# A change to a kernel

A Trainium2 kernel in raw Bass. Each change is traced through the code before it is run; then its result is given, and at the end why.

## The inputs

From the reference program:

~~~python
D_MODEL = 1024
BATCH = 1
SEQ = 1024
DEPTH = 2
N_A = max(1, DEPTH // 2)
N_B = DEPTH - N_A
D_CONV = D_MODEL
CONV_K = 3
N_HEADS = 16
HEAD_DIM = D_MODEL // N_HEADS
D_ATTN = N_HEADS * HEAD_DIM
Q_BLOCK = 128
EPS = 1e-6
DEPTH_2 = 1
HEAD_DIM_2 = 64
SWA_HEADS = 8
SWA_KV_HEADS = 2
SWA_GROUP = SWA_HEADS // SWA_KV_HEADS
WINDOW = 128
DIFF_HEADS = 4
DIFF_VDIM = 2 * HEAD_DIM_2
BLOCK = 128
D_FF = 2816
CONV_WIDTH = 3
RMS_EPS = 1e-6
NEG_INF = -1e30
SWA_Q = SWA_HEADS * HEAD_DIM_2
SWA_KV = SWA_KV_HEADS * HEAD_DIM_2
DIFF_QK = DIFF_HEADS * 2 * HEAD_DIM_2
DIFF_V = DIFF_HEADS * DIFF_VDIM
IN_COLS = SWA_Q + 2 * SWA_KV + 2 * DIFF_QK + DIFF_V + 2 * D_MODEL
_drawn_inputs = setup_inputs
def setup_inputs(seed=0):
    out = dict(first_inputs(seed))
    for name, value in second_inputs(seed + 1).items():
        if name != "x":
            out[name + "_2"] = value
    return out
def setup_inputs(seed=0):
    import zlib
    import numpy as np
    out = dict(_drawn_inputs(seed))
    spreads = {}
    factors = {'a_mod_b': 3.803,
     'a_norm_g': 3.612,
     'kv_mod_b': 8.0,
     'kv_norm_g': 8.0,
     'b_mod_b': 8.0,
     'b_norm_g': 8.0,
     'final_norm_g': 2.803,
     'norm1_g_2': 8.0,
     'swa_sinks_2': 200.0,
     'diff_subln_g_2': 45.981,
     'norm2_g_2': 8.0,
     'conv_b_2': 25.121,
     'final_g_2': 22.742}
    for name, (base, spread) in spreads.items():
        noise = np.random.default_rng([zlib.crc32(name.encode()), seed]).standard_normal(out[name].shape)
        drawn = base * np.exp(spread * noise) if base else spread * noise
        out[name] = __import__('jax').numpy.asarray(drawn.astype(out[name].dtype))
    for name, factor in factors.items():
        out[name] = (out[name] * factor).astype(out[name].dtype)
    return out
~~~

## The kernel

This version passes the check below. Parts that the changes do not touch are left out, as marked.

~~~python
from contextlib import ExitStack
import numpy as np
import concourse.bass as bass
from concourse import mybir
F32 = mybir.dt.float32
F32R = mybir.dt.float32r
ALU = mybir.AluOpType
ACT = mybir.ActivationFunctionType
AX_X = mybir.AxisListType.X
P = 128
T = 1024
D = 1024
KC = D // P
# ... lines 14 to 19 left out
MASKED = -1e30
# ... lines 21 to 26 left out
SWA_COL, KA_COL, VA_COL, QD_COL, KD_COL, VD_COL, GA_COL, GD_COL = 0, 512, 640, 768, 1280, 1792, 2304, 3328
QSCALE = DH ** -0.5
ROWS0 = [("c", 8), ("c_2", 8), ("a_mod_b", 24), ("a_norm_g", 8), ("a_conv_w", 24), ("kv_mod_b", 16),
# ... lines 30 to 36 left out
A_SHIFT, A_SCALE, A_GATE, KV_SHIFT, KV_SCALE, B_SHIFT, B_SCALE, B_GATE = range(8)
# ... lines 38 to 40 left out
FIRST_MODS = 2
def unit_list():
    def both(name, cols):
        return [(name, col, 0, KC, (0, 1)) for col in cols]
# ... lines 45 to 51 left out
    cols = ([SWA_COL + n * P for n in range(4)] + [QD_COL + n * P for n in range(4)] + [KA_COL]
            + [KD_COL + n * P for n in range(4)] + [VA_COL] + [VD_COL + n * P for n in range(4)]
            + [GA_COL + n * P for n in range(8)] + [GD_COL + n * P for n in range(8)])
    units += both("w_in_2", [cols[2], cols[3], cols[0], cols[1]] + cols[4:])
# ... lines 56 to 61 left out
UNITS = unit_list()
U_AIN = 0
U_AOUT = U_AIN + 4 * KC
U_KV = U_AOUT + 2 * KC
U_QZ = U_KV + 2 * KC
U_BOUT = U_QZ + 2 * KC
U_IN2 = U_BOUT + 2 * KC
# ... lines 69 to 76 left out
def in2_kind(u):
    return "parts" if u < U_IN2 + 13 else "value" if u < U_IN2 + 18 else "gate"
# ... lines 79 to 99 left out
QUADS = {U_KV: U_AOUT, U_IN2: U_BOUT, U_FFN: U_OUT2}
ASIDE = {u + i: i for u in QUADS for i in range(2)}
OPENING = (U_AIN + 2, U_AIN + 3)
ASIDE.update({u: u - OPENING[0] for u in OPENING})
# ... lines 104 to 117 stand in the diff
STICK_BANK = (0, 2, 0, 1, 2, 0, 2, 3)
STICK_BANK_BACK = (3, 2, 2, 3, 3, 2, 2, 3)
# ... lines 120 to 183 left out
        before = [used[b] for b in takes if used[b] is not None]
# ... lines 185 to 191 left out
def program(nc, a, out, known):
    names = {}
    ctx = ExitStack()
    with ctx:
        def sem(name):
            return ctx.enter_context(nc.semaphore(name))
        base = -(-nc.sbuf_base // 64) * 64
        KIB = 1024
        AT_X, AT_A, AT_B = base, base + 32 * KIB, base + 96 * KIB
        AT_W = base + 160 * KIB
        AT_M = AT_W + 24 * KIB
        AT_C = AT_M + 20 * KIB
        def at(name, offset, shape, dt=F32):
            return nc.alloc_sbuf_tensor_at(name, [P] + shape, dt, offset=offset)
# ... lines 206 to 213 left out
        ident = at("ident", AT_C, [P])
        ones = at("ones", AT_C + 512, [P])
        cols = at("cols", AT_C + 1024, [3 * P])
# ... lines 217 to 220 left out
        vec_rows = at("vec_rows", AT_A, [3, P])
        lam_rows = at("lam_rows", AT_A + 28 * KIB, [640])
# ... lines 223 to 229 left out
        xn = at("xn", AT_M, [2, HALF])
# ... lines 231 to 263 left out
        PS = ctx.enter_context(nc.psum_tensor("PS", [P, 8, HALF], F32))
# ... lines 265 to 280 left out
        def aside_place(u, part):
            return (0, 4 * ASIDE[u] + 2 * part) if u in OPENING else (part, 4 + 2 * ASIDE[u])
# ... lines 283 to 377 left out
                return opBf[:, 1, j % 2, HALF:T]
            return squares[:, j % 2, HALF:T]
# ... lines 380 to 385 stand in the diff
        w_in = [sem(f"w_in{s}") for s in range(2)]
        mod_in = [sem(f"mod_in{s}") for s in range(2)]
        x_out = sem("x_out")
        x_back = [sem(f"x_back{j}") for j in range(KC)]
        stored = [sem(f"stored{s}") for s in range(2)]
        v_stored = [sem(f"v_stored{s}") for s in range(2)]
        head_in = [sem(f"head_in{s}") for s in range(2)]
        value_in = [sem(f"value_in{s}") for s in range(2)]
        q_in = [sem(f"q_in{c}") for c in range(KC)]
        q_half = [[sem(f"q_half{c}_{hf}") for hf in range(2)] for c in range(4)]
        k_in, v_in = [[sem(f"k_in{s}_{hf}") for hf in range(2)] for s in range(3)], [sem(f"v_in{s}") for s in range(2)]
        row_gone = [sem(f"row_gone{s}") for s in range(4)]
        g_in = sem("g_in")
        x_half = [sem(f"x_half{hf}") for hf in range(2)]
        seven_in = [sem(f"seven_in{s}") for s in range(2)]
        in2_stored = [sem(f"in2_stored{row}") for row in range(2)]
        rstd_out, rstd_in, gates_in = sem("rstd_out"), sem("rstd_in"), sem("gates_in")
        gates_late = sem("gates_late")
        z_stored = [sem(f"z_stored{s}") for s in range(2)]
        z_chunk = [sem(f"z_chunk{k}") for k in range(KC)]
        z_group = {(0, 1): sem("z_group_a"), (0, 2): sem("z_group_b"), (1, 0): sem("z_group_c"), (1, 2): sem("z_group_d")}
        total = {}
        def now(s):
            return total.get(id(s), 0)
        def step(s, *name, by=1):
            total[id(s)] = now(s) + by
            if name:
                names[name] = now(s)
        def at(*name):
            return known.get(name, 0)
        def split_by(u):
            return dve_done if u in SPLIT_BY_DVE else pool_done
        def reader(u):
            if u < U_AOUT:
                return act_done if u % 4 in (0, 3) else dve_done
            if u >= U_FFN:
                return act_done if u % 2 == 0 else dve_done
            on_act = (range(U_KV + KC, U_QZ), range(U_QZ + KC, U_BOUT), range(U_IN2 + 13, U_BRANCH))
            return act_done if any(u in r for r in on_act) else dve_done
# ... lines 425 to 449 left out
        def second_loads(sp):
            def dup(slot, hf, rows, name, cols_of):
                for part in range(2):
                    for place in range(2):
                        sp.dma_start(keys[slot][part][place * DH:(place + 1) * DH, cols_of].bitcast(F32),
                                     k2_dram[part, rows, cols_of]).then_inc(k_in[slot][hf], 16)
                        step(k_in[slot][hf], *name, by=16)
# ... lines 457 to 469 left out
            def swa_keys_values(g):
# ... lines 471 to 473 left out
                for e in range(2):
# ... lines 475 to 477 left out
                    step(v_in[g], "v_in", "swa", g, by=16)
            def diff_value(j):
# ... lines 480 to 482 left out
                step(v_in[j % 2], "v_in", "diff", j, by=16)
            def queries(c):
                for e in range(2):
                    for part in range(2):
                        sp.dma_start(opA[part * DH:(part + 1) * DH, e, c, :].bitcast(F32),
                                     q2_dram[part, c * P + e * DH:c * P + (e + 1) * DH, :]).then_inc(q_in[c], 16)
                        step(q_in[c], "q_in", c, by=16)
            def query_half(c, e, hf):
                t = slice(hf * HALF, (hf + 1) * HALF)
                for part in range(2):
                    sp.dma_start(opA[part * DH:(part + 1) * DH, e, c, t].bitcast(F32),
                                 q2_dram[part, c * P + e * DH:c * P + (e + 1) * DH, t]).then_inc(q_half[c][hf], 16)
                    step(q_half[c][hf], "q_half", c, hf, by=16)
            def branch_weights(n):
                u = U_BRANCH + n
                for w, col0, row0, chunks, k0 in source(u):
                    src = w[row0:row0 + chunks * P, col0:col0 + P].rearrange("(k p) n -> p k n", p=P)
                    sp.dma_start(branch_raw(n)[:, k0:k0 + chunks, :], src).then_inc(w_in[u % 2], 16)
                    step(w_in[u % 2], "w_in", u, by=16)
# ... lines 502 to 528 left out
            for n in EARLY_GATES:
                sp.dma_start(gates[:, n, :], gate_dram[n]).then_inc(gates_in, 16)
                step(gates_in, "gates_in", by=16)
# ... lines 532 to 552 left out
        def stick_pe(pe):
# ... lines 554 to 607 left out
            pe.wait_ge(reader(U_BOUT - 1), at("free", U_BOUT - 1))
            pe.wait_ge(reader(U_BOUT - 2), at("free", U_BOUT - 2))
# ... lines 610 to 765 left out
        def stick_act(act):
            for n in range(STICK_ITEMS + OUT_LAG + 1):
                if n < STICK_ITEMS:
# ... lines 769 to 777 left out
                    act.activation(z, z, ACT.Sigmoid, scale=-1.0).then_inc(act_done, 1)
# ... lines 779 to 791 left out
        def second_act(act):
# ... lines 793 to 841 left out
            def factor(h):
                act.wait_ge(pe_done, at("sec_ss", h))
                r = half_tile(h)[:, 0, :]
                act.activation(r, PS[:, turn_bank(PLACE[None, h]), :], ACT.Ln, scale=1.0 / P).then_inc(act_done, 1)
                step(act_done, "sec_ln", h)
                act.wait_ge(act_done, at("sec_ln", h))
                act.activation(r, r, ACT.Exp, scale=-0.5).then_inc(act_done, 1)
# ... lines 849 to 873 left out
        def stick_dve(dve):
            def finish(j, hf, n):
                dve.wait_ge(pe_done, at("stick_v", n))
                dve.wait_ge(reader(U_BOUT - 1), at("free", U_BOUT - 1))
# ... lines 878 to 895 left out
        def second_dve(dve):
            def swa_probs(x):
# ... lines 898 to 907 left out
                for b in range(NQ):
                    k = slice(b * 2 * P, (b + 1) * 2 * P)
                    dve.tensor_tensor_reduce(out=prob[x % PROBS][:, k], in0=bias[:, hf, k],
                                             in1=banks(2 * (x % 2))[:, k], scale=1.0,
# ... lines 912 to 917 left out
            def diff_probs(x):
# ... lines 919 to 925 left out
                for m in (1, 0):
# ... lines 927 to 939 left out
                    dve.tensor_tensor_reduce(out=pair[(x - SWA_STEPS) % PAIRS][m][:, 0:w], in0=bias[:, 0, T - w:],
                                             in1=PS[:].rearrange("p b t -> p (b t)")[:, bank * HALF:bank * HALF + w],
                                             scale=1.0, scalar=-MASKED * 1e3, op0=ALU.add, op1=ALU.min,
# ... lines 943 to 1006 left out
        def _(sp):
            def vectors(t, rs):
                r = 0
                for n, many in rs:
# ... lines 1011 to 1013 left out
                    sp.dma_start(vec_rows[r:r + many, t, :], v).then_inc(vec_in[min(t, 1)], 16)
                    step(vec_in[min(t, 1)], "vec_in", min(t, 1), by=16)
                    r += many
            def first_mod(g, ks):
                name, part, _ = MODS[g]
                for kc in ks:
                    sp.dma_start(first_mods[g][:, kc, :], a[name][0, kc * P:(kc + 1) * P, part * D:(part + 1) * D]).then_inc(first_mod_in[g][kc], 16)
                    step(first_mod_in[g][kc], "first_mod_in", g, kc, by=16)
            def first_weights(u):
                for w, col0, row0, chunks, k0 in source(u):
                    src = w[row0:row0 + chunks * P, col0:col0 + P].rearrange("(k p) n -> p k n", p=P)
                    sp.dma_start(w_raw[:, u % 2, k0:k0 + chunks, :], src).then_inc(w_in[u % 2], 16)
                    step(w_in[u % 2], "w_in", u, by=16)
            vectors(0, ROWS0)
            for tb in range(NT):
                sp.dma_start(x_rows[:, tb, :], a["x"][0, tb * P:(tb + 1) * P, :]).then_inc(x_in[tb], 16)
                step(x_in[tb], "x_in", tb, by=16)
            first_mod(0, range(KC))
            first_weights(0)
            sp.wait_ge(dve_done, at("vec_zero"))
            vectors(1, ROWS1)
# ... lines 1035 to 1042 stand in the diff
                    kc, h = divmod(n % MOD_PIECES, 2)
                    w = a[name]
                    if len(w.shape) == 3:
                        w = w[0]
                    if n >= FIRST_PIECE + 2:
                        sp.wait_ge(dve_done, at("mod_step", n - 2))
                    else:
                        sp.wait_ge(pe_done, at("mod_sum", 1))
                    if n == EARLY_PIECES:
                        sp.wait_ge(pe_done, at("v_T", U_QZ - 1))
                    sp.dma_start(mod_raw[:, n % 2, :],
                                 w[kc * P:(kc + 1) * P, part * D + h * HALF:part * D + (h + 1) * HALF]).then_inc(mod_in[n % 2], 16)
                    step(mod_in[n % 2], "mod_in", n, by=16)
            def weights(u):
                if not (u < 2 or u - 2 in NO_UNIT):
                    sp.wait_ge(split_by(u - 2), at("split", u - 2))
                for n, (w, col0, row0, chunks, k0) in enumerate(source(u)):
                    src = w[row0:row0 + chunks * P, col0:col0 + P].rearrange("(k p) n -> p k n", p=P)
                    sp.dma_start(w_raw[:, u % 2, k0:k0 + chunks, :], src).then_inc(w_in[u % 2], 16)
                    step(w_in[u % 2], "w_in", u, by=16)
            def spill(n):
                sp.wait_ge(dve_done, at("x_free", n))
                sp.dma_start(x_dram, X[:].rearrange("p k t -> p (k t)")).then_inc(x_out, 16)
                step(x_out, "x_out", n, by=16)
            def reload(n):
# ... lines 1068 to 1072 left out
                for j in range(KC):
                    sp.dma_start(X[:, j, :], x_dram[:, j * T:(j + 1) * T]).then_inc(x_back[j], 16)
                    step(x_back[j], "x_back", n, j, by=16)
            def head_loads(h):
# ... lines 1077 to 1088 left out
                step(head_in[h % 2], "head_in", h, by=16)
                sp.dma_start(hin[lo_at, s, 0, :].bitcast(F32), k_dram[1, rows, :]).then_inc(head_in[h % 2], 16)
                step(head_in[h % 2], "head_in", h, by=16)
                for part in range(2):
                    for place in (hi_at, lo_at):
                        sp.dma_start(hin[place, s, 1 + part, :].bitcast(F32), q_dram[part, rows, :]).then_inc(head_in[h % 2], 16)
                        step(head_in[h % 2], "head_in", h, by=16)
# ... lines 1096 to 1100 left out
                step(value_in[h % 2], "value_in", h, by=16)
            def spill_half(q, hf):
# ... lines 1103 to 1105 left out
                step(x_half[hf], "x_half", q, hf, by=16)
            def reload_half_spilled(q, j):
# ... lines 1108 to 1114 left out
                step(x_back[j], "x_back", 2 if q == U_FFN else 1, j, by=16)
            def spill_rstd():
# ... lines 1117 to 1119 left out
                step(rstd_out, "rstd_out", by=16)
            def reload_rstd():
# ... lines 1122 to 1124 left out
                step(rstd_in, "rstd_in", by=16)
            def seven_load(q, i):
# ... lines 1127 to 1134 left out
                for row in range(2):
                    src = seven_columns(q, i, row)
                    sp.dma_start((w_raw, w_odd)[i % 2][:, row], src.rearrange("(k p) n -> p k n", p=P)).then_inc(seven_in[i % 2], 16)
                    step(seven_in[i % 2], "seven_in", q, i, by=16)
            def z_load(hf, g, k):
# ... lines 1140 to 1153 left out
                for part in range(2):
                    sp.dma_start(z_operand(hf, g, part, k).bitcast(F32), z_dram[f, part, :, hf * HALF:(hf + 1) * HALF]).then_inc(loaded, 16)
                    step(loaded, "z_in", hf, g, k, by=16)
            def row_gains():
                sp.wait_ge(pe_done, at("unit", down_unit(0, 1, KC - 1), 0))
                for e in range(2):
# ... lines 1160 to 1167 stand in the diff
                if u == U_QZ + 4:
                    spill(0)
                if u == U_BOUT + 2:
                    for h in range(HEADS):
                        head_loads(h)
                if u == U_BOUT + 3:
                    weights(u)
# ... lines 1175 to 1182 left out
                    for i in range(SEVENS[U_IN2]):
                        seven_load(U_IN2, i)
# ... lines 1185 to 1191 stand in the diff
                    for j in range(KC):
                        reload_half_spilled(U_IN2, j)
                if u == U_BRANCH + 5:
                    sp.wait_ge(pe_done, at("unit", U_BRANCH + 1, 1))
                    for n in LATE_GATES:
                        sp.dma_start(gates[:, n, :], gate_dram[n]).then_inc(gates_late, 16)
                        step(gates_late, "gates_late", by=16)
# ... lines 1199 to 1204 left out
                    sp.wait_ge(dve_done, at("seven_w", U_FFN, SEVENS[U_FFN] - 2, P4))
                    sp.wait_ge(pool_done, at("seven_sum", U_FFN, SEVENS[U_FFN] - 2, P3))
# ... lines 1207 to 1213 stand in the diff
                        z_load(0, 1, k)
                if U_DOWN + 6 <= u < U_DOWN + 9:
# ... lines 1216 to 1231 left out
                if u - 2 in MOD_AT:
                    mod_loads(MOD_AT[u - 2])
            for tb in range(NT):
                sp.wait_ge(dve_done, at("row_out", tb))
                sp.dma_start(out[0, tb * P:(tb + 1) * P, :], M[ROW_PLACES[tb % 4]][:]).then_inc(row_gone[tb % 4], 16)
                step(row_gone[tb % 4], "row_gone", tb, by=16)
# ... lines 1238 to 1240 left out
        def _(pool):
            pool.wait_ge(pool_done, now(pool_done))
            pool.memset(ident[:], 0.0).then_inc(pool_done, 1)
            step(pool_done)
            pool.wait_ge(pool_done, now(pool_done))
            pool.affine_select(out=ident[:], in_=ident[:], compare_op=ALU.not_equal, fill=1.0, base=0,
# ... lines 1247 to 1255 left out
            pool.tensor_scalar(eps_of[:], ident[:], P * EPS, None, ALU.mult).then_inc(pool_done, 1)
# ... lines 1257 to 1262 left out
            def split(u):
# ... lines 1264 to 1266 left out
                if u in OPENING:
# ... lines 1268 to 1274 left out
                if u not in AFTER_PAIR:
                    pool.wait_ge(w_in[u % 2], at("w_in", u))
                    if u - 2 in OPENING:
                        pool.wait_ge(pe_done, at("unit", u - 4, 1))
                    elif u >= 2 and u not in OPENING and u - 2 not in NO_UNIT and u - 2 not in AHEAD:
# ... lines 1280 to 1288 left out
            def stick_consts():
# ... lines 1290 to 1303 left out
                pool.tensor_copy(ident_r[:], ident[:]).then_inc(pool_done, 1)
# ... lines 1305 to 1314 left out
            def stick_pool():
                def finish(j, hf):
                    t = slice(hf * HALF, (hf + 1) * HALF)
                    pool.wait_ge(dve_done, at("stick_o", j, hf))
                    pool.wait_ge(pe_done, at("unit", U_BOUT - 1, 1))
# ... lines 1320 to 1423 left out
            def weight_sums(q, i):
                a11, a12, a21, a22 = (seven_raw(i, r, k) for r in range(2) for k in range(2))
                for which, in0, in1, op in ((P5, a21, a22, ALU.add), (P6, seven_sum(P5), a11, ALU.subtract),
# ... lines 1427 to 1432 left out
                    else:
                        pool.wait_ge(x_half[1], at("x_half", q, 1))
                        pool.wait_ge(dve_done, at("xn", NORM_OF[q], 2 * KC - 1))
# ... lines 1436 to 1438 left out
            for u in range(len(UNITS)):
                if u == U_BOUT:
# ... lines 1441 to 1449 left out
                if u == U_BOUT + 1:
                    stick_pool()
        @block.tensor
        def _(pe):
            def product(ps, hi_w, lo_w, rhs, chunks, k0, name, ready=None, hf=0):
                for k in range(chunks):
                    if ready is not None:
                        pe.wait_ge(pool_done if ready == "att" else dve_done, at("h_" + ready, k, hf))
# ... lines 1458 to 1462 left out
            def unit(u, op_in, ready=None, turned=None):
                s = u % 2
                halves = UNITS[u][4]
                pe.wait_ge(split_by(u), at("split", u))
                if u >= 2:
                    former = u - (4 if u - 2 in OPENING else 2)
                    pe.wait_ge(reader(former), at("free", former))
                for hf in halves:
                    rhs = lambda part, k: op_in[:, part, k, hf * HALF:(hf + 1) * HALF]
                    product(PS[:, bank(u, hf), :], w_hi[:, s], w_lo[:, s], rhs, UNITS[u][3], 0, ("unit", u, hf), ready, hf)
                    if len(halves) == 1:
# ... lines 1474 to 1482 stand in the diff
                    unit(u0 + i, op_in, None if i % KC else ready)
                    if i == KC:
                        for n in norms:
                            norm_sum(n, 0)
            def quad(u, op_in, ready, norms):
                for first, hf in ((0, 0), (2, 0), (2, 1), (0, 1)):
# ... lines 1489 to 1491 left out
                    if first == 0:
                        pe.wait_ge(dve_done, at("free", QUADS[u] + KC - 1 + KC * hf))
                    for k in range(KC):
                        pe.wait_ge(dve_done, at("h_" + ready, k, hf))
# ... lines 1496 to 1509 left out
            def pair(u, op_in, ready, turned=None):
                pe.wait_ge(pool_done, at("split", u))
                pe.wait_ge(pool_done, at("split", u + 1))
                if u >= 2:
                    pe.wait_ge(reader(u - 2), at("free", u - 2))
                if u >= 2:
                    pe.wait_ge(reader(u - 1), at("free", u - 1))
                for hf in range(2):
                    for k in range(KC):
                        pe.wait_ge(dve_done, at("h_" + ready, k, hf))
# ... lines 1520 to 1577 left out
            def turn_block(i, row):
                u, first = in2_unit(i, row), seven_bank(i, P1) + 2 * row
                pe.wait_ge(dve_done, at("block", U_IN2, i, 0, 1))
                for kb in range(NT):
                    ins = pe.transpose(PS[:, first + kb // 4, (kb % 4) * P:(kb % 4 + 1) * P],
                                       block_tile(U_IN2, i, row)[:, kb * P:(kb + 1) * P], ident[:])
# ... lines 1584 to 1620 left out
            def turn_row(tb):
# ... lines 1622 to 1624 left out
                for j in range(KC):
                    ins = pe.transpose(PS[:, row_bank(tb) + j // 4, (j % 4) * P:(j % 4 + 1) * P],
                                       X[:, j, tb * P:(tb + 1) * P], ident[:])
                ins.then_inc(pe_done, 1)
                step(pe_done, "row_T", tb)
            def mod_sum(g):
                to, acc = (PS[:, 7, 3 * P:4 * P], first_accs[1]) if g == 1 else (PS[:, 6, 0:P], mod_acc)
                if g < FIRST_MODS:
# ... lines 1633 to 1647 left out
            def opening(u, op_in, ready):
                for first, hf in ((0, 0), (2, 0), (0, 1), (2, 1)):
# ... lines 1650 to 1652 left out
                    if (first, hf) == (2, 0):
                        pe.wait_ge(act_done, at("rstd", ready, 1))
                        pe.wait_ge(dve_done, at("mod_out", 1))
                    for k in range(KC):
                        pe.wait_ge(dve_done, at("h_" + ready, k, hf))
# ... lines 1658 to 1666 left out
            pe.wait_ge(vec_in[0], at("vec_in", 0))
            pe.transpose(PS[:, 7, 0:P], vec_rows[:, 0, :], ident[:]).then_inc(pe_done, 1)
            step(pe_done, "vec_T")
            for n in range(2 * KC + 2):
                if n < 2 * KC:
# ... lines 1672 to 1676 left out
                    for b in range(4):
                        ins = pe.transpose(PS[:, n % 4, b * P:(b + 1) * P],
# ... lines 1679 to 1693 stand in the diff
            opening(U_AIN, opA, "a")
            for n in range(4, 4 * KC):
                unit(U_AIN + n, opA)
            by_half(U_AOUT, opB, "y", ("kv",))
# ... lines 1698 to 1704 left out
            by_half(U_BOUT, opA, "att", ("fin1", "n1"))
# ... lines 1706 to 1709 left out
            for n in range(KC):
# ... lines 1711 to 1713 left out
                if n >= 2:
                    pe.wait_ge(reader(u - 2), at("free", u - 2))
# ... lines 1716 to 1742 left out
        def _(act):
            def act_norm(n, hf):
                t = slice(hf * HALF, (hf + 1) * HALF)
                if n == "n1":
                    act.wait_ge(dve_done, at("mean_n1", hf))
                    act.wait_ge(act_done, now(act_done))
                    act.activation(M[3][:, t], M[3][:, t], ACT.Ln, bias=small[:, EPS_COL:EPS_COL + 1],
                                   scale=1.0 / D).then_inc(act_done, 1)
                    step(act_done)
                    act.wait_ge(act_done, now(act_done))
                    act.activation(M[3][:, t], M[3][:, t], ACT.Exp, scale=-0.5).then_inc(act_done, 1)
                    step(act_done, "rstd2", hf)
                else:
                    act.wait_ge(pe_done, at("norm_sum", n, hf))
                    act.wait_ge(act_done, now(act_done))
                    act.activation(M[1][:, t], PS[:, 4 + hf, :], ACT.Ln, bias=small[:, EPS_COL:EPS_COL + 1],
                                   scale=1.0 / D).then_inc(act_done, 1)
                    step(act_done)
                    act.wait_ge(act_done, now(act_done))
                    act.activation(M[1][:, t], M[1][:, t], ACT.Exp, scale=-0.5).then_inc(act_done, 1)
                    step(act_done, "rstd", n, hf)
            def act_v(u, x):
# ... lines 1765 to 1775 left out
                names[("free", u)] = names[("vt", u)]
# ... lines 1777 to 1783 left out
            def store_v(u, x, dst):
                act.wait_ge(act_done, at("v_hi", u))
                act.dma_start(dst, vplain[:, u % 2, 0, :]).then_inc(v_stored[u % 2], 16)
                step(v_stored[u % 2], "v_stored", u, by=16)
            def act_part(n, x, shift):
                hf, j = divmod(x, KC)
                s = x % 2
                act.wait_ge(dve_done, at("xn", n, x))
                act.wait_ge(act_done, now(act_done))
                act.activation(hn_of(n, x), xn[:, s, :], ACT.Identity, bias=mod[:, shift, j:j + 1],
                               scale=small[:, GS + j:GS + j + 1]).then_inc(act_done, 1)
                step(act_done, "hn", n, x)
                act.wait_ge(act_done, now(act_done))
                act.activation(opA[:, 0, j, hf * HALF:(hf + 1) * HALF], hn_of(n, x), ACT.Copy).then_inc(act_done, 1)
# ... lines 1798 to 1848 left out
            def square(n, j, hf):
# ... lines 1850 to 1862 left out
                if n == "fin1":
# ... lines 1864 to 1867 left out
                    act.activation(M[4][:, t], X[:, j, t], ACT.Square, scale=cols[:, c:c + 1]).then_inc(act_done, 1)
                    step(act_done, "sq", "n1", j, hf)
            act.wait_ge(dve_done, at("cols"))
            act.wait_ge(act_done, now(act_done))
            act.activation(small[:, SILU_C:SILU_C + 16], cols[:, 0:16], ACT.Silu).then_inc(act_done, 1)
# ... lines 1873 to 1887 left out
            for j in range(KC):
                u = U_AIN + 4 * j
# ... lines 1890 to 1898 left out
                names[("free", u)] = names[("cs", j, 1)]
# ... lines 1900 to 1905 left out
                names[("free", u + 3)] = names[("sz", j, 1)]
# ... lines 1907 to 1912 left out
            def weight_high(q, i, which):
# ... lines 1914 to 1923 left out
                else:
                    act.wait_ge(x_half[which == P3], at("x_half", q, int(which == P3)))
                    act.wait_ge(dve_done, at("xn", NORM_OF[q], 2 * KC - 1))
# ... lines 1927 to 1939 left out
            def snap(q, i, n):
# ... lines 1941 to 1945 left out
                elif n == 2 and q == U_IN2:
# ... lines 1947 to 1949 left out
                    elif in2_kind(u) == "parts" and i:
# ... lines 1951 to 1968 left out
            def in2_use(i, row):
# ... lines 1970 to 1987 left out
                else:
                    act.activation(in2_stage(row, 0), in2_halves(i, row), ACT.Copy, scale=in2_scale(in2_place(u))).then_inc(act_done, 1)
# ... lines 1990 to 2071 left out
            def act_hl(u, former, scale):
# ... lines 2073 to 2076 left out
                act.activation(stage[:, u % 2, 0, :], banks(bank(u, 0)), ACT.Copy, scale=scale).then_inc(act_done, 1)
# ... lines 2078 to 2147 left out
            def z_store(f):
                act.wait_ge(dve_done, at("fl", f, 1))
                act.wait_ge(act_done, at("fh", f, 1))
                for part in range(2):
                    src = opB[:, part, QK + 2 * (f % 2):QK + 2 * (f % 2) + 2, 0:HALF].bitcast(F32)
                    act.dma_start(z_dram[f, part].rearrange("p (h t) -> p h t", h=2), src).then_inc(z_stored[f % 2], 16)
                    step(z_stored[f % 2], "z_stored", f, by=16)
            def first_tap(f, hf):
# ... lines 2156 to 2161 left out
                act.activation(yt[:, hf, :], first_tile(f)[:, hf * HALF:(hf + 1) * HALF], ACT.Identity, bias=cols[:, b:b + 1],
                               scale=cols[:, w:w + 1]).then_inc(act_done, 1)
# ... lines 2164 to 2243 left out
            def column_rstd(hf):
# ... lines 2245 to 2247 left out
                act.activation(r, PS[:, 2 * hf, 0:NQ], ACT.Ln, bias=small[:, EPS_COL:EPS_COL + 1],
                               scale=1.0 / D).then_inc(act_done, 1)
                step(act_done)
                act.wait_ge(act_done, now(act_done))
                act.activation(r, r, ACT.Exp, scale=-0.5).then_inc(act_done, 1)
# ... lines 2253 to 2262 left out
        def _(dve):
# ... lines 2264 to 2282 left out
            def mod_unit(u):
                if u - 1 in MOD_SUM_IN:
                    mod_out(MOD_SUM_IN[u - 1])
                if u in MOD_AT:
                    mod_steps(MOD_AT[u])
            def mod_out(g):
# ... lines 2289 to 2293 left out
                dve.tensor_tensor(mod[:, g, :], sums, cols[:, b:b + KC], ALU.add).then_inc(dve_done, 1)
                step(dve_done, "mod_out", g)
            def gains(gname, scale):
                g = cols[:, C[gname]:C[gname] + KC]
                dve.wait_ge(dve_done, now(dve_done))
                dve.scalar_tensor_tensor(out=small[:, GS:GS + KC], in0=mod[:, scale, :], scalar=1.0, in1=g,
                                         op0=ALU.add, op1=ALU.mult).then_inc(dve_done, 1)
                step(dve_done)
            def sq_add(n, j, hf):
                t = slice(hf * HALF, (hf + 1) * HALF)
                slot = M[4][:, t] if n == "n1" else (M[0] if j % 2 == 0 else M[2])[:, t] if n == "a" else sq_slot(n, j)
                total = M[3] if n == "n1" else M[1]
                if j == 0:
                    dve.wait_ge(act_done, at("sq", n, j, hf))
# ... lines 2308 to 2331 left out
            def xn_part(n, x, dead):
                r = M[3] if n == "n1" else M[1]
                hf, j = divmod(x, KC)
                t = slice(hf * HALF, (hf + 1) * HALF)
                if not (n == "n1" or j):
                    dve.wait_ge(act_done, at("rstd", "kv" if n == "b" else n, hf))
                if n == "a" and x == 0:
                    dve.wait_ge(pe_done, at("norm_sum", "a", 1))
                if dead is not None and j == 0:
                    dve.wait_ge(pe_done, at("unit", dead[hf], hf))
                dve.wait_ge(dve_done, now(dve_done))
                dve.tensor_tensor(xn[:, x % 2, :], X[:, j, t], r[:, t], ALU.mult).then_inc(dve_done, 1)
                step(dve_done, "xn", n, x)
            def lo_part(n, x):
                hf, j = divmod(x, KC)
                t = slice(hf * HALF, (hf + 1) * HALF)
                dve.wait_ge(act_done, at("hi", n, x))
                dve.wait_ge(dve_done, now(dve_done))
                dve.tensor_tensor(opA[:, 1, j, t], hn_of(n, x), opA[:, 0, j, t].bitcast(F32),
# ... lines 2351 to 2360 stand in the diff
            def dve_split(u):
                raw, hi, lo = blocks(u)
                dve.wait_ge(act_done, at("w_hi", u))
# ... lines 2364 to 2366 left out
            def half_stage(n, q, gate, back, norms, gname, scale, dead):
# ... lines 2368 to 2371 left out
                for i in range(2 * KC):
                    hf, j = divmod(i, KC)
                    if n == "kv":
                        mod_unit(u0 + i)
# ... lines 2376 to 2380 left out
                    if i == KC:
                        gains(gname, scale)
                        if n == "n1":
                            c = C["final_norm_g"]
                            dve.wait_ge(dve_done, now(dve_done))
                            dve.tensor_tensor(small[:, GS:GS + KC], small[:, GS:GS + KC], cols[:, c:c + KC], ALU.mult).then_inc(dve_done, 1)
# ... lines 2387 to 2392 left out
                    if KC < i < 2 * KC - 1:
                        xn_part(n, j - 1, dead)
                adds(KC - 1, 1)
                xn_part(n, KC - 2, dead)
                xn_part(n, KC - 1, dead)
# ... lines 2398 to 2403 left out
                for x in range(KC, 2 * KC + 1):
                    if x < 2 * KC:
                        xn_part(n, x, dead)
# ... lines 2407 to 2409 left out
            dve.memset(vec_rows[:, 1:3, :], 0.0).then_inc(dve_done, 1)
# ... lines 2411 to 2413 left out
            dve.tensor_copy(cols[:, 0:P], PS[:, 7, 0:P]).then_inc(dve_done, 1)
            step(dve_done, "cols")
            def first_steps(g, ks):
                for kc in ks:
                    src = SILU_C + 8 * MODS[g][2] + kc
                    c = small[:, src:src + 1]
                    acc = first_accs[g]
                    dve.wait_ge(first_mod_in[g][kc], at("first_mod_in", g, kc))
                    if kc == 0:
                        dve.wait_ge(act_done, at("silu_c"))
                        dve.wait_ge(dve_done, now(dve_done))
                        dve.tensor_scalar(acc[:], first_mods[g][:, kc, :], c, None, ALU.mult).then_inc(dve_done, 1)
                        step(dve_done, "first_step", g, kc)
                    else:
                        dve.wait_ge(dve_done, now(dve_done))
                        dve.scalar_tensor_tensor(out=acc[:], in0=first_mods[g][:, kc, :], scalar=c,
# ... lines 2430 to 2441 stand in the diff
                step(dve_done)
# ... lines 2443 to 2452 stand in the diff
                                     scalar=-LAM_INIT, in1=small[:, LAM + 2:LAM + 3], op0=ALU.add,
                                     op1=ALU.subtract).then_inc(dve_done, 1)
            step(dve_done)
# ... lines 2456 to 2459 left out
            dve.tensor_scalar(small[:, SUBG:SUBG + 1], cols[:, C["diff_subln_g_2"]:C["diff_subln_g_2"] + 1],
# ... lines 2461 to 2463 left out
            def conv(src, w, j, kc, hf, bias_col, name):
                t0 = hf * HALF
                b = None if bias_col is None else cols[:, bias_col:bias_col + 1]
                o = yt[:, hf, :]
                w_of = lambda tap: cols[:, w + tap * kc + j:w + tap * kc + j + 1]
# ... lines 2469 to 2476 left out
                for tap, back in ((1, 1), (0, 2)):
                    lo = max(0, back - t0)
                    dve.wait_ge(dve_done, now(dve_done))
                    dve.scalar_tensor_tensor(out=o[:, lo:], in0=src[:, t0 + lo - back:t0 + HALF - back],
                                             scalar=w_of(tap), in1=o[:, lo:], op0=ALU.mult, op1=ALU.add).then_inc(dve_done, 1)
# ... lines 2482 to 2489 stand in the diff
                    dve.wait_ge(act_done, at("cs", j, hf))
                    dve.wait_ge(dve_done, now(dve_done))
# ... lines 2492 to 2497 stand in the diff
                    conv(M[0], cw, j, KC, hf, None, None)
                mod_unit(u + 2)
                for hf in range(2):
# ... lines 2501 to 2505 left out
                names[("free", u + 2)] = did_free
                mod_unit(u + 3)
# ... lines 2508 to 2520 left out
            def residual(n, u, gate, j, hf, back=None):
# ... lines 2522 to 2531 left out
                names[("free", u)] = names[("x_new", n, j, hf)]
            half_stage("kv", U_KV, A_GATE, None, ("kv",), "kv_norm_g", KV_SCALE, (U_AOUT - 1, U_AOUT - 1))
            def hl_lo(u, scale):
                dve.wait_ge(act_done, at("hl_hi", u))
                dve.wait_ge(dve_done, now(dve_done))
                dve.scalar_tensor_tensor(out=stage[:, u % 2, 1, :], in0=banks(bank(u, 0)),
                                         scalar=scale, in1=stage[:, u % 2, 0, :].bitcast(F32), op0=ALU.mult,
                                         op1=ALU.subtract).then_inc(dve_done, 1)
                step(dve_done, "hl_lo", u)
                names[("free", u)] = names[("hl_lo", u)]
            for i in QUAD_ORDER + tuple(range(4, KC)):
                mod_unit(U_KV + i)
                hl_lo(U_KV + i, 1.0)
            mod_unit(U_KV + KC)
            mod_unit(U_KV + KC + 1)
            parts("b", "b_norm_g", B_SCALE, U_QZ - 1)
            names[("x_free", 0)] = now(dve_done)
            for n in range(KC):
                mod_unit(U_QZ + n)
                hl_lo(U_QZ + n, QSCALE)
            for n in range(KC, 2 * KC + 1):
                mod_unit(U_QZ + n)
            stick_dve(dve)
            half_stage("n1", U_IN2, B_GATE, 0, ("fin1", "n1"), "norm1_g_2", SCALE1, (U_BOUT + KC - 1, U_BOUT + 2 * KC - 1))
# ... lines 2556 to 2593 left out
            def in2_low(i, row):
                u = in2_unit(i, row)
                if in2_kind(u) != "parts":
# ... lines 2597 to 2646 left out
            def scale_x(n, gname, j, hf):
                t = slice(hf * HALF, (hf + 1) * HALF)
                c = C[gname] + j
# ... lines 2650 to 2838 left out
~~~

## The check

Each version is built for the chip and then run in the instruction-level simulator with its race detector on. The run must end, and the outputs must be finite and agree with the reference within bounds. A version can fail by a data race, a semaphore race, a deadlock, NaN or inf, wrong values, a read of memory that it has not written, or a refusal by the build. The simulator fills memory that was never written with NaN and refuses most reads of bytes that still belong to an earlier tile.

## Change 1, to the kernel above

~~~diff
--- before.py
+++ after.py
@@ -104,14 +104,14 @@
 SPLIT_BY_DVE = {v for u, u0 in QUADS.items() for v in list(range(u0 + 2, u0 + 2 * KC)) + list(range(u, u + 4))}
 UPPER = {u + i for u in QUADS for i in range(2, 6)} | set(OPENING)
 FIRST_PIECE = FIRST_MODS * MOD_PIECES
-MOD_AT = {u: range(FIRST_PIECE + 4 * u, FIRST_PIECE + 4 * u + 4) for u in range(U_AOUT)}
+MOD_AT = {u + (u >= 4): range(FIRST_PIECE + 4 * u, FIRST_PIECE + 4 * u + 4) for u in range(U_AOUT)}
 MOD_AT.update({U_KV + 4 + i: range(FIRST_PIECE + 4 * (U_AOUT + i), FIRST_PIECE + 4 * (U_AOUT + i) + 4) for i in range(4)})
 EARLY_PIECES = FIRST_PIECE + 4 * U_AOUT + MOD_PIECES
 for _g in range(3):
     for _i, (_a, _b) in enumerate(((0, 6), (6, 11), (11, 16))):
         MOD_AT[U_QZ + 6 + 3 * _g + _i] = range(EARLY_PIECES + 16 * _g + _a, EARLY_PIECES + 16 * _g + _b)
-MOD_SUM_IN = {U_AIN + 4 * j: FIRST_MODS + j - 1 for j in range(1, KC)}
-MOD_SUM_IN[U_AOUT + 1] = FIRST_MODS + KC - 1
+MOD_SUM_IN = {U_AIN + 4 * j + 1: FIRST_MODS + j - 1 for j in range(1, KC)}
+MOD_SUM_IN[U_AOUT + 2] = FIRST_MODS + KC - 1
 MOD_SUM_IN[U_KV + 8] = FIRST_MODS + KC
 MOD_SUM_IN.update({U_QZ + 9 + 3 * g: FIRST_MODS + KC + 1 + g for g in range(3)})
 STICK_ORDER = (6, 7, 0, 1, 4, 5, 2, 3)
@@ -380,6 +380,7 @@
         def banks(b):
             return PS[:, b:b + 2, :].rearrange("p b t -> p (b t)")
         pe_done, act_done, dve_done, pool_done = sem("pe_done"), sem("act_done"), sem("dve_done"), sem("pool_done")
+        lam_in = sem("lam_in")
         vec_in = [sem(f"vec_in{s}") for s in range(2)]
         first_mod_in = [[sem(f"first_mod_in{g}_{kc}") for kc in range(KC)] for g in range(FIRST_MODS)]
         x_in = [sem(f"x_in{tb}") for tb in range(NT)]
@@ -1035,8 +1036,8 @@
             vectors(2, ROWS2)
             sp.dma_start(small[:, SINK:SINK + 8], a["swa_sinks_2"].to_broadcast([P, 8])).then_inc(vec_in[1], 16)
             step(vec_in[1], "vec_in", 1, by=16)
-            sp.dma_start(lam_rows[:, 0:256], a["diff_lambda_2"].rearrange("o f d -> o (f d)").to_broadcast([P, 256])).then_inc(vec_in[1], 16)
-            step(vec_in[1], "vec_in", 1, by=16)
+            sp.dma_start(lam_rows[:, 0:256], a["diff_lambda_2"].rearrange("o f d -> o (f d)").to_broadcast([P, 256])).then_inc(lam_in, 16)
+            step(lam_in, "lam_in", by=16)
             def mod_loads(pieces):
                 for n in pieces:
                     name, part, _ = MODS[n // MOD_PIECES]
@@ -1160,8 +1161,8 @@
                     src = a["final_g_2"][e * HALF:(e + 1) * HALF].rearrange("(o d) -> o d", o=1)
                     sp.dma_start(g_rows[:, e, HALF:T], src.to_broadcast([P, HALF])).then_inc(g_in, 16)
                     step(g_in, "g_in", by=16)
+            first_mod(1, range(KC))
             first_weights(1)
-            first_mod(1, range(KC))
             weights(OPENING[0])
             weights(OPENING[1])
             for u in range(2, len(UNITS)):
@@ -1185,7 +1186,10 @@
                 if u in NO_UNIT or u in AHEAD:
                     continue
                 if u in OPENING:
-                    mod_loads(MOD_AT[u - 2])
+                    weights(u + 2)
+                    if u == OPENING[1]:
+                        for v in range(2):
+                            mod_loads(MOD_AT[v])
                     continue
                 if u == U_BRANCH + 3:
                     reload_rstd()
@@ -1207,7 +1211,7 @@
                 if u == U_DOWN + 2:
                     for k in range(KC):
                         z_load(0, 0, k)
-                if u != U_BOUT + 3:
+                if u != U_BOUT + 3 and u - 2 not in OPENING:
                     weights(u)
                 if U_DOWN + 2 <= u < U_DOWN + 6:
                     for k in range(2 * (u - U_DOWN - 2), 2 * (u - U_DOWN - 1)):
@@ -1474,9 +1478,9 @@
                         names[("unit", u, 1 - hf)] = names[("unit", u, hf)]
                     if turned is not None and hf == 0:
                         turn_v(pe, turned)
-                    if u in MOD_SUM_IN and hf == halves[0]:
-                        if u - 1 in OPENING:
-                            pe.wait_ge(reader(u - 1), at("free", u - 1))
+                    if u in MOD_SUM_IN and hf == halves[-1 if u < U_AOUT else 0]:
+                        if u - 2 in OPENING:
+                            pe.wait_ge(reader(u - 2), at("free", u - 2))
                         mod_sum(MOD_SUM_IN[u])
             def by_half(u0, op_in, ready, norms):
                 for i in range(2 * KC):
@@ -1679,15 +1683,14 @@
                                            x_rows[:, 4 * hf + b, j * P:(j + 1) * P], ident[:])
                     ins.then_inc(pe_done, 1)
                     step(pe_done, "x_T", n)
-                if n == KC:
-                    pe.wait_ge(vec_in[1], at("vec_in", 1))
-                    pe.wait_ge(dve_done, at("cols"))
-                    for t in (1, 2):
-                        ins = pe.transpose(PS[:, 7, t * P:(t + 1) * P], vec_rows[:, t, :], ident[:])
-                    ins.then_inc(pe_done, 1)
-                    step(pe_done, "vec_T2")
                 if n >= 2:
                     square_sum(n - 2)
+            pe.wait_ge(vec_in[1], at("vec_in", 1))
+            pe.wait_ge(dve_done, at("cols"))
+            for t in (1, 2):
+                ins = pe.transpose(PS[:, 7, t * P:(t + 1) * P], vec_rows[:, t, :], ident[:])
+            ins.then_inc(pe_done, 1)
+            step(pe_done, "vec_T2")
             for g in range(FIRST_MODS):
                 mod_sum(g)
             pe.wait_ge(act_done, at("x_set", 2 * KC - 1))
@@ -2351,10 +2354,10 @@
                                   ALU.subtract).then_inc(dve_done, 1)
                 step(dve_done, "lo", n, x)
                 names[("h_" + n, j, hf)] = names[("lo", n, x)]
-            def parts(n, gname, scale, u_last):
+            def parts(n, gname, scale, u_last, ready=0):
                 gains(gname, scale)
                 for x in range(2 * KC + 1):
-                    if x < 2 * KC:
+                    if ready <= x < 2 * KC:
                         xn_part(n, x, None if u_last is None else (u_last, u_last))
                     if x:
                         lo_part(n, x - 1)
@@ -2430,12 +2433,9 @@
                                                  in1=acc[:], op0=ALU.mult, op1=ALU.add).then_inc(dve_done, 1)
                         step(dve_done, "first_step", g, kc)
             first_steps(0, range(KC))
-            dve.wait_ge(pe_done, at("vec_T2"))
-            dve.wait_ge(dve_done, now(dve_done))
-            dve.tensor_copy(cols[:, P:3 * P], PS[:, 7, P:3 * P]).then_inc(dve_done, 1)
-            step(dve_done)
+            first_steps(1, range(3))
             for i in range(2):
-                dve.wait_ge(vec_in[1], at("vec_in", 1))
+                dve.wait_ge(lam_in, at("lam_in"))
                 dve.wait_ge(dve_done, now(dve_done))
                 dve.tensor_tensor(lam_rows[:, 512 + 64 * i:576 + 64 * i], lam_rows[:, 128 * i:128 * i + 64],
                                   lam_rows[:, 128 * i + 64:128 * i + 128], ALU.mult).then_inc(dve_done, 1)
@@ -2443,10 +2443,19 @@
             dve.wait_ge(dve_done, now(dve_done))
             dve.reduce_sum(small[:, LAM:LAM + 2], lam_rows[:, 512:640].rearrange("p (i d) -> p i d", i=2), AX_X).then_inc(dve_done, 1)
             step(dve_done, "lam_sum")
-            first_steps(1, range(KC))
+            first_steps(1, range(3, KC - 2))
+            dve.wait_ge(pe_done, at("vec_T2"))
+            dve.wait_ge(dve_done, now(dve_done))
+            dve.tensor_copy(cols[:, P:3 * P], PS[:, 7, P:3 * P]).then_inc(dve_done, 1)
+            step(dve_done)
+            first_steps(1, range(KC - 2, KC))
+            dve.wait_ge(vec_in[1], at("vec_in", 1))
             mod_out(0)
+            xn_part("a", 0, None)
+            xn_part("a", 1, None)
             mod_out(1)
-            parts("a", "a_norm_g", A_SCALE, None)
+            parts("a", "a_norm_g", A_SCALE, None, 2)
+            mod_unit(U_AIN)
             dve.wait_ge(act_done, at("lam_exp"))
             dve.wait_ge(dve_done, now(dve_done))
             dve.scalar_tensor_tensor(out=small[:, LAMS:LAMS + 1], in0=small[:, LAM + 3:LAM + 4],
@@ -2482,8 +2491,8 @@
                     step(dve_done, *(name or ()))
             for j in range(KC):
                 u = U_AIN + 4 * j
-                mod_unit(u)
-                mod_unit(u + 1)
+                if j:
+                    mod_unit(u)
                 for hf in range(2):
                     t = slice(hf * HALF, (hf + 1) * HALF)
                     dve.wait_ge(pe_done, at("unit", u + 1, 1))
@@ -2492,6 +2501,7 @@
                     dve.tensor_tensor(M[0][:, t], cs[:, hf, :], PS[:, bank(u + 1, hf), :], ALU.mult).then_inc(dve_done, 1)
                     step(dve_done, "cu", j, hf)
                 names[("free", u + 1)] = names[("cu", j, 1)]
+                mod_unit(u + 1)
                 for hf in range(2):
                     if j:
                         dve.wait_ge(act_done, at("yh", j - 1, hf))
~~~

### Trace

**Step 1. The diff, hunk by hunk.**
- Tables: `MOD_AT` keys from 4 up move by one, to 0..3 and 5..32. `MOD_SUM_IN` moves to 5, 9, ..., 29 and `U_AOUT + 2`.
- New semaphore `lam_in`, used by the `lam_rows[:, 0:256]` load instead of `vec_in[1]`.
- SP: `first_mod(1)` goes before `first_weights(1)`. Weights 4 and 5 go out in turns 2 and 3; `mod_loads` for keys 0 and 1 come after both.
- PE: `mod_sum` runs after the last half below `U_AOUT` and waits on `reader(u - 2)`. The `vec_T2` transposes (bank 7) move behind the `x_T` loop.
- `parts` gains `ready`.
- DVE opening: first steps of group 1 are cut in 3 + 3 + 2, the `cols` copy moves, and `xn_part("a", 0)` and `xn_part("a", 1)` go before `mod_out(1)` and `gains`.
- DVE loop: `mod_unit(0)` moves to the opening, and `mod_unit(u + 1)` goes behind `cu`.

**Step 2. Mod tables.** With 16 pieces a group, group 2 has keys 0..3 and its sum in unit 5. Group 3 has keys 5..8 and its sum in unit 9. Group 9 has keys 29..32 and its sum in unit 34.
Can DVE start group 3 before `mod_sum(2)`? `mod_unit(5)` stands after `cu` of j = 1, which waits `("unit", 5, 1)`; PE's `mod_sum(2)` follows that product and needs key 3, done in j = 0. `mod_out(2)` comes at `mod_unit(6)`. No cycle arises. The wait inside `mod_steps` is in omitted lines.
For the last trip, `mod_unit(32)` runs at i = 0 of `half_stage("kv", ...)`, `mod_sum(9)` in unit 34, and `mod_out(9)` at i = 3. The tables agree.

**Step 3. SP order.** Turn 2 issues `weights(4)`, waiting on `split(2)`. Turn 3 issues `weights(5)`, waiting on `split(3)`, then pieces 32..39. Piece 39 waits for `mod_step` 37, in `mod_unit(1)`, now after `cu` of j = 0, which needs unit 1 only. Turns 4 and 5 skip weights through `u - 2 not in OPENING` and load keys 2 and 3. Turn 6 loads weights 6 and finds no key 4; turn 7 loads key 5. Turn 34 loads key 32 after `weights(34)`, provided that 34 is not in `NO_UNIT` or `AHEAD`, whose definitions are left out. The w_raw slots still wait for the split two units earlier. No loop shows.

**Step 4. PSUM bank 6.** `mod_sum(2)` writes `PS[:, 6, 0:P]` in unit 5. Could unit 3 still have a reader there? `u - 2 in OPENING` gives 3, and the wait is on `reader(3)`, ACT's `("free", 3)`. The unit guarded is the same one that the old form named from unit 4. Closed.

**Step 5. `lam_in`.** DVE waits `lam_in` for its full 16 before multiplying `lam_rows`. The `vec_in[1]` count no longer includes that load, and PE and DVE both wait for the new full count. The `SINK` load stays on `vec_in[1]`, and DVE waits for it before `mod_out(0)`. Nothing is unordered here.

**Step 6. Bank 7.** `vec_T2` fills columns P..3P of bank 7, `mod_sum(1)` writes columns 3P..4P, and DVE copies P..3P. The Trainium skill's PSUM page says that two engines in one bank and quadrant collide even at different columns.
DVE's copy now precedes `first_steps(1, range(KC - 2, KC))`. `mod_sum(1)` must have step 7 of group 1 as its input; its exact wait is left out. With that wait the copy is finished first, since each later step waits `now(dve_done)`. This place holds as far as it is printed.

**Step 7. The xn slots.** `xn` has two slots. Parts 0 and 1 fill slots 0 and 1. In `parts(..., 2)`, x = 0 issues nothing; x = 1 issues `lo_part(0)`, which waits `("hi", "a", 0)`. Then x = 2 overwrites slot 0, already consumed by `hn` 0 before `hi` 0. x = 3 refills slot 1 after `lo_part(1)`. At x = 16 only `lo_part(15)` runs. The reuse is sound.

**Step 8. What ACT consumes behind `xn`.** In `act_part` the wait is `act.wait_ge(dve_done, at("xn", n, x))`, then one on `act_done`, then
`act.activation(hn_of(n, x), xn[:, s, :], ACT.Identity, bias=mod[:, shift, j:j + 1], scale=small[:, GS + j:GS + j + 1])`.
So ACT reads three things made by DVE: `xn`, the shift row of `mod`, and `small[:, GS + j]`. Does reaching `("xn", "a", 0)` imply all three?

The shift is group 0, and `mod_out(0)` stands before `xn_part("a", 0, None)`; each DVE instruction waits `now(dve_done)`, so the shift is covered.

The scale is written by `gains("a_norm_g", A_SCALE)`, inside `parts`. In the old order `gains` ran first, so its count lay below that of `xn` 0, and the `xn` wait covered it. In the new order DVE runs `mod_out(0)`, `xn` 0, `xn` 1, `mod_out(1)`, `gains`. With `xn` 0 at count N, `xn` 1 is N + 1, and `mod_out(1)` and `gains` are later still. ACT is released at N.

**Step 9. Can anything else hold ACT back?** The diff has no ACT hunk. In `act_part` the other wait is on ACT's own counter. Earlier ACT waits that are printed concern `cols`, and `norm_sum` inside `act_norm`, both below `gains`. PE waits for `mod_out(1)` in `opening` only before the second group of units, and that holds PE, not ACT. `lo_part(0)` runs after `gains` but waits for ACT, the wrong direction. The ACT lines just before its j loop, where `act_part("a", ...)` must be called, are left out; nothing printed shows a wait for `gains` there.

Thus the activations for x = 0 and x = 1 read `GS + 0` and `GS + 1` while DVE's write of `GS:GS + KC` is unordered with them. In time, `hn` 0 can start when `xn` 0 ends, while DVE still has `xn` 1, `mod_out(1)` and `gains` to do. `gains` is the first writer of those columns in the printed code, so the value may also be NaN. From x = 2 on, `xn` follows `gains` and is sound.

**Step 10. Remaining places.** `mod_unit(U_AIN)` moved behind `parts`, and `if j:` avoids a repeat. `vec_rows` lies at `AT_A`; if `opA` shares those bytes, as its place suggests, DVE's wait on `vec_T2` still comes before `xn` 0. All operands keep legal engines and memories.

**Step 11. Weighing.** The tables, SP order, bank 7 and slots hold. One fault remains: ACT's read of `small[:, GS + j]` for x = 0 and 1 has no order against DVE's `gains` write, on every schedule. The race detector is expected to report that pair first; NaN from the unwritten gain would be the second form. Only an omitted ACT wait could save the version.

Verdict before the run: it fails with a data race (chance of passing: 14 in 100).

### Result

The version read memory that it had not written, or went out of bounds.

~~~text
RuntimeError: Attempt to read data for sbuf tensor small_64 (id: 21) accessed memory that's uninitialized
~~~

## Trying a fix

Steps 8 and 9 found it. The message's `small_64` is likely tensor `small`, whose `GS` columns `hn` 0 reads before `gains` first writes them. The repair must make ACT wait for a named `gains` count, keeping both early `xn` parts ahead of `mod_out(1)`.

~~~diff
--- before.py
+++ after.py
@@ -1792,4 +1792,6 @@
                 hf, j = divmod(x, KC)
                 s = x % 2
+                if n == "a" and x < 2:
+                    act.wait_ge(dve_done, at("gains", "a_norm_g"))
                 act.wait_ge(dve_done, at("xn", n, x))
                 act.wait_ge(act_done, now(act_done))
@@ -2302,5 +2304,5 @@
                 dve.scalar_tensor_tensor(out=small[:, GS:GS + KC], in0=mod[:, scale, :], scalar=1.0, in1=g,
                                          op0=ALU.add, op1=ALU.mult).then_inc(dve_done, 1)
-                step(dve_done)
+                step(dve_done, "gains", gname)
             def sq_add(n, j, hf):
                 t = slice(hf * HALF, (hf + 1) * HALF)
~~~

The first two activations now wait for the count of `gains`, which covers every column of `GS`. `gains` waits on DVE's own counter and, through `mod_out(1)`, on PE, neither of which needs `hn`, so no cycle shows. No increment is added, so counts stay. The risk is another reader in the left-out ACT lines that relied on `lam_sum` to cover the `SINK` load, or a second fault in the moved mod tables. Chance of passing: 76 in 100.

The patched version passed the check.

The pass confirms that the missing order behind `small` was the fault and that no second one showed; neither hunk was tested alone, and the patched version was not run on a chip. The patch cures it. `hn` 0 and 1 read the gains, which `gains` makes from the row that `mod_out(1)` writes, so the new wait asks for no more than their data. The ACT lines that call `act_part("a", ...)` are left out; if they take x = 0 first, a wait there alone would do.

## Why change 1 failed

The deciding rule comes from the code: of DVE's own work, a wait on `dve_done` covers only what stands at or below its count. Before the change `gains` ran ahead of every `xn` part, so the `xn` wait covered the scale as well. A chip could be harmed too (not run): the Trainium skill's architecture page says that engines synchronise only through semaphores, so ACT could scale by stale bytes.

The trace in hindsight. The cause was reached in steps 8 and 9; step 11 went wrong on the form. It said that "the race detector is expected to report that pair first; NaN from the unwritten gain would be the second form". It assumed, unchecked, that the ordering report precedes the memory check.

Step 9 held the needed facts: `gains` is "the first writer of those columns in the printed code", and ACT can start when `xn` 0 ends, with three pieces of DVE work still to come. The check lists "a read of memory that it has not written" as its own failure, and that kind fitted these facts beside the data race that the verdict named. The NaN that step 11 gave as the second form was also off: the message shows the read itself refused. Step 3 says that `cu` of j = 0 "needs unit 1 only". That is too narrow, since `cu` also waits for ACT's `("cs", j, hf)`, whose count at j = 0 frees unit 0. No loop follows from it.

A recount of the tables (keys 5..8, sums in units 5, 9, 34) holds, and the patched version keeps what steps 2 to 7 describe. The trace named no second fault, and the run showed none.

To carry over. When a producer is moved ahead of another write on the same engine, check every operand of the consumer that waits on it, since a single count may have covered several. If the uncovered operand's first writer comes later and the consumer can start before it, forecast an unwritten read rather than a race.
